# A change to a kernel

A Trainium2 kernel in Tile. Each change is traced through the code before it is run; then its result is given, and at the end why.

## The inputs

From the reference program:

~~~python
D_MODEL = 2048
BATCH = 1
SEQ = 256
DEPTH = 4
N_MIXERS = 3
EPS = 1e-6
BLOCK = 128
NEG_INF = -1e30
N_BUCKETS = 32
MAX_DISTANCE = 128
N_BIAS_HEADS = 32
MEM_LEN = 256
MEM_HEADS = 4
MEM_HEAD_DIM = 256
MEM_WIDTH = MEM_HEADS * MEM_HEAD_DIM
SELF_WIDTH = D_MODEL
BRANCH_WIDTH = SELF_WIDTH + MEM_WIDTH
A_HEADS = 16
A_Q_LORA = 1536
A_KV_LORA = 512
A_NOPE = 128
A_ROPE = 64
A_V = 128
ROPE_THETA = 10000.0
A_IN = A_Q_LORA + A_KV_LORA + A_ROPE + MEM_WIDTH + BRANCH_WIDTH
B_HEADS = N_BIAS_HEADS
B_KV_HEADS = 4
B_HEAD_DIM = 64
IDX_HEADS = 16
IDX_DIM = 64
IDX_TOPK_MAX = 256
B_IN = (B_HEADS * B_HEAD_DIM + 2 * B_KV_HEADS * B_HEAD_DIM + IDX_HEADS * IDX_DIM
        + IDX_DIM + IDX_HEADS + MEM_WIDTH + BRANCH_WIDTH)
C_HEADS = N_BIAS_HEADS
C_KV_HEADS = 4
C_HEAD_DIM = 64
WINDOW = 128
C_IN = C_HEADS * C_HEAD_DIM + 2 * C_KV_HEADS * C_HEAD_DIM + MEM_WIDTH + BRANCH_WIDTH
N_A = (DEPTH + 2) // 3
N_B = (DEPTH + 1) // 3
N_C = DEPTH // 3
_drawn_inputs = setup_inputs
def setup_inputs(seed: int = 0) -> dict:
    key = jax.random.key(seed)
    ks = jax.random.split(key, 16)
    nrm = jax.random.normal
    f32 = jnp.float32
    return {
        "x": nrm(ks[0], (BATCH, SEQ, D_MODEL), f32),
        "mem": nrm(ks[1], (BATCH, MEM_LEN, D_MODEL), f32),
        "norm_in": 1.0 + 0.02 * nrm(ks[2], (DEPTH, D_MODEL), f32),
        "final_norm": 1.0 + 0.02 * nrm(ks[3], (D_MODEL,), f32),
        "mem_norm": 1.0 + 0.02 * nrm(ks[4], (D_MODEL,), f32),
        "rel_bias": 0.2 * nrm(ks[5], (N_BUCKETS, N_BIAS_HEADS), f32),
        "w_in_a": nrm(ks[6], (N_A, D_MODEL, A_IN), f32) * D_MODEL ** -0.5,
        "a_q_norm": 1.0 + 0.02 * nrm(ks[7], (N_A, A_Q_LORA), f32),
        "w_uq": nrm(ks[8], (N_A, A_Q_LORA, A_HEADS * (A_NOPE + A_ROPE)), f32) * A_Q_LORA ** -0.5,
        "a_kv_norm": 1.0 + 0.02 * nrm(ks[9], (N_A, A_KV_LORA), f32),
        "w_ukv": nrm(ks[10], (N_A, A_KV_LORA, A_HEADS * (A_NOPE + A_V)), f32) * A_KV_LORA ** -0.5,
        "w_in_b": nrm(ks[11], (N_B, D_MODEL, B_IN), f32) * D_MODEL ** -0.5,
        "w_in_c": nrm(ks[12], (N_C, D_MODEL, C_IN), f32) * D_MODEL ** -0.5,
        "c_sinks": nrm(ks[13], (N_C, C_HEADS), f32),
        "w_mem_kv": nrm(ks[14], (DEPTH, D_MODEL, 2 * MEM_WIDTH), f32) * D_MODEL ** -0.5,
        "w_out": nrm(ks[15], (DEPTH, BRANCH_WIDTH, D_MODEL), f32) * BRANCH_WIDTH ** -0.5,
    }
def setup_inputs(seed=0):
    import zlib
    import numpy as np
    out = dict(_drawn_inputs(seed))
    spreads = {}
    factors = {'norm_in': 3.601,
     'final_norm': 2.943,
     'mem_norm': 8.0,
     'a_q_norm': 8.0,
     'a_kv_norm': 8.0,
     'c_sinks': 5.247}
    for name, (base, spread) in spreads.items():
        noise = np.random.default_rng([zlib.crc32(name.encode()), seed]).standard_normal(out[name].shape)
        drawn = base * np.exp(spread * noise) if base else spread * noise
        out[name] = __import__('jax').numpy.asarray(drawn.astype(out[name].dtype))
    for name, factor in factors.items():
        out[name] = (out[name] * factor).astype(out[name].dtype)
    return out
~~~

## The kernel

This version passes the check below.

~~~python
import math
from contextlib import ExitStack
import concourse.bass as bass
import concourse.tile as tile
from concourse import mybir
from concourse._compat import with_exitstack
F32 = mybir.dt.float32
F32R = mybir.dt.float32r
I32 = mybir.dt.int32
AF = mybir.ActivationFunctionType
OP = mybir.AluOpType
AX = mybir.AxisListType
P = 128
S = 256
D = 2048
EPS = 1e-6
NEG = -1e30
TAKEN = -3e38
BIG = 3e38
A_QL, A_KVL, A_ROPE, A_NOPE = 1536, 512, 64, 128
MEMW = 1024
ST = 2
N_TAB = 384
PQ, AUX, WR = 5, 3, 5
@with_exitstack
def kernel_body(ctx: ExitStack, tc: tile.TileContext, a: dict, out: bass.AP,
                             kinds=(0, 1, 2, 0)):
    nc = tc.nc
    depth = len(kinds)
    cst = ctx.enter_context(tc.tile_pool(name="cst", bufs=1))
    wp = ctx.enter_context(tc.tile_pool(name="wp", bufs=1))
    act = ctx.enter_context(tc.tile_pool(name="act", bufs=1))
    wk = ctx.enter_context(tc.tile_pool(name="wk", bufs=1))
    ps = ctx.enter_context(tc.tile_pool(name="ps", bufs=1, space=bass.MemoryType.PSUM))
    dr = ctx.enter_context(tc.tile_pool(name="dr", bufs=1, space=bass.MemoryType.DRAM))
    def misc(name, dt=F32):
        return ps.tile([P, 512], dt, name=name, tag="mp", bufs=4)
    def tmp(name, n=512, dt=F32):
        return wk.tile([P, n], dt, name=name, tag=f"t{n}", bufs=3)
    def small(name, n, dt=F32, bufs=None):
        return wk.tile([P, n], dt, name=name, tag=f"s{n}" if bufs is None else name,
                       bufs=bufs or 6)
    def f32(ap):
        return ap.bitcast(F32)
    def part_tile(dt=F32R):
        return wk.tile([P, 512], dt, name="hl", tag="hl", bufs=3)
    def copy_act(o, i, scale=1.0):
        nc.scalar.activation(o, i, AF.Copy, scale=scale)
    def split(hi, lo, src):
        copy_act(hi, src)
        nc.vector.tensor_sub(lo, src, f32(hi))
    x = [cst.tile([P, D], F32, name=f"x{t}") for t in range(2)]
    xin = a["x"].rearrange("b (t p) d -> t p (b d)", p=P)
    min_ = a["mem"].rearrange("b (t p) d -> t p (b d)", p=P)
    gvec = cst.tile([P, P], F32, name="gvec")
    nc.scalar.dma_start(gvec, a["l_norms"])
    def features(src, c, eng):
        q = act.tile([P, 4, S], F32, name="ft", tag="pq", bufs=PQ)
        for k in range(0, 4, 2):
            eng.dma_start(q[:, k:k + 2, :], src[:, 4 * c + k:4 * c + k + 2, :])
        return q
    mft = [features(a["l_mem"], c, nc.scalar) for c in range(2)]
    ident = cst.tile([P, P], F32, name="ident")
    nc.scalar.dma_start(ident, a["c_ident"])
    warm = small("warm", 2)
    nc.vector.memset(warm, 0.0)
    nc.scalar.activation(warm, warm, AF.Exp)
    identr = cst.tile([P, P], F32R, name="identr")
    nc.vector.tensor_copy(identr, ident)
    ones = cst.tile([P, P], F32, name="ones")
    nc.vector.memset(ones, 1.0)
    caus = cst.tile([P, S], F32, name="caus")
    cos = cst.tile([P, 2, A_ROPE], F32, name="cos")
    sin = cst.tile([P, 2, A_ROPE], F32, name="sin")
    nsink = cst.tile([P, 32], F32, name="nsink")
    def late_constants():
        for c in range(2):
            for t in range(2):
                cs = slice(c * 1024, (c + 1) * 1024)
                tc.keep_in_program_order(nc.sync.dma_start(x[t][:, cs], xin[t][:, cs]))
        tc.keep_in_program_order(nc.gpsimd.dma_start(caus, a["c_caus"]))
        tc.keep_in_program_order(nc.gpsimd.dma_start(cos, a["c_cos"].rearrange("(t p) d -> p t d", p=P)))
        tc.keep_in_program_order(nc.gpsimd.dma_start(sin, a["c_sin"].rearrange("(t p) d -> p t d", p=P)))
        sk = a["c_sinks"]
        tc.keep_in_program_order(nc.gpsimd.dma_start(
            nsink, bass.AP(tensor=sk.tensor, offset=sk.offset, ap=[[0, P], [1, 32]])))
        nc.vector.tensor_scalar(nsink, nsink, -1.0, None, op0=OP.mult)
    flat = [dr.tile([32, N_TAB], F32, name=f"flat{v}") for v in range(2)]
    tabs = [[dr.tile([P, 8, N_TAB], F32, name=f"tab{v}{g}") for g in range(4)] for v in range(2)]
    def bias_table(v):
        oh = wk.tile([32, N_TAB], F32, name="oh", tag="t512", bufs=3)
        nc.gpsimd.dma_start(oh, a["c_onehot"])
        rb = wk.tile([32, 32], F32, name="rb", tag="rb", bufs=1)
        nc.gpsimd.dma_start(rb, a["rel_bias"])
        mk = wk.tile([32, N_TAB], F32, name=f"mk{v}", tag="t512", bufs=3)
        nc.gpsimd.dma_start(mk, a["c_tabmask"][v])
        pt = misc("pt")
        nc.tensor.matmul(pt[:32, :N_TAB], rb, oh, start=True, stop=True)
        tb = act.tile([P, 2, 4, S], F32, name=f"tb{v}", tag="y", bufs=2)[:32, 0, :2, :].rearrange(
            "p a b -> p (a b)")[:, :N_TAB]
        nc.vector.tensor_add(tb, pt[:32, :N_TAB], mk)
        nc.gpsimd.dma_start(flat[v], tb)
    def table_copies(v, g):
        src = bass.AP(tensor=flat[v].tensor, offset=flat[v].offset + g * 8 * N_TAB,
                      ap=[[0, P], [1, 8 * N_TAB]])
        tc.keep_in_program_order(nc.gpsimd.dma_start(tabs[v][g].rearrange("p h n -> p (h n)"), src))
    def rsqrt_mean(dst, ssq, n):
        m = ssq.shape[-1]
        v = small("rv", m)
        nc.vector.tensor_scalar(v, ssq, 1.0 / n, EPS, op0=OP.mult, op1=OP.add)
        i0 = small("ri", m, I32)
        nc.vector.tensor_scalar(i0, v.bitcast(I32), 1, None, op0=OP.arith_shift_right)
        i1 = small("rj", m, I32)
        nc.vector.tensor_scalar(i1, i0, -1.0, float(0x5F3759DF), op0=OP.mult, op1=OP.add)
        y = i1.bitcast(F32)
        for it in range(3):
            u = small("ru", m)
            nc.vector.scalar_tensor_tensor(u, y, -0.5, y, op0=OP.mult, op1=OP.mult)
            w = small("rw", m)
            nc.vector.tensor_mul(w, u, v)
            y2 = dst if it == 2 else small("ry", m)
            nc.vector.scalar_tensor_tensor(y2, w, 1.5, y, op0=OP.add, op1=OP.mult)
            y = y2
    def spread(dst, cols):
        pr = misc("spr")
        for t in range(2):
            dg = wk.tile([P, S], F32, name="dg", tag="z", bufs=3)[:, :P]
            nc.vector.tensor_scalar(dg, ident, cols[:, t:t + 1], None, op0=OP.mult)
            nc.tensor.matmul(pr[:, t * P:(t + 1) * P], ones, dg, start=True, stop=True)
        nc.vector.tensor_copy(dst, pr[:, :S])
    def to_features(dst, t, src, gcol, n=4):
        tp = misc("tp")
        for j in range(n):
            nc.tensor.transpose(tp[:, j * P:(j + 1) * P], src[:, j * P:(j + 1) * P], ident)
        xg = tmp("xg")
        nc.vector.tensor_mul(xg[:, :n * P].rearrange("p (j c) -> p j c", j=n),
                             tp[:, :n * P].rearrange("p (j c) -> p j c", j=n),
                             gvec[:, gcol:gcol + n][:, :, None].to_broadcast([P, n, P]))
        sl = slice(t * P, (t + 1) * P)
        g3 = xg[:, :n * P].rearrange("p (j c) -> p j c", j=n)
        split(dst[:, 0, :n, sl], dst[:, 1, :n, sl], g3)
    def weighted_parts(dst, src, gcol):
        for k in range(4):
            g = gvec[:, gcol + k:gcol + k + 1]
            copy_act(dst[:, 0, k, :], src[:, k, :], scale=g)
            nc.vector.scalar_tensor_tensor(dst[:, 1, k, :], src[:, k, :], g, f32(dst)[:, 0, k, :],
                                           op0=OP.mult, op1=OP.subtract)
    def square_sum(col, src):
        junk = tmp("junk")
        nc.scalar.activation(junk[:, :src.shape[-1]], src, AF.Square, accum_out=col)
    def stage(w, k0, m, cols):
        n = cols[1] if len(cols) == 2 else cols[1] * cols[4]
        wr = wp.tile([P, ST * 512], F32, name="wr", tag="wr", bufs=WR)
        src = w[k0 * P:(k0 + m) * P, :].rearrange("(k p) n -> p k n", p=P)
        dst = wr[:, :m * n].rearrange("p (k n) -> p k n", k=m)
        if len(cols) == 2:
            nc.sync.dma_start(dst, src[:, :, cols[0]:cols[0] + n])
        else:
            c0, r, step, off, width = cols
            for k in range(m):
                nc.sync.dma_start(dst[:, k, :].rearrange("p (r c) -> p r c", r=r),
                                  src[:, k, c0:c0 + r * step].rearrange("p (r c) -> p r c", r=r)
                                  [:, :, off:off + width])
        return wr, n
    def parts_of(wr, c0, n):
        wh = wp.tile([P, 512], F32R, name="wh", tag="wh", bufs=3)
        wl = wp.tile([P, 512], F32R, name="wl", tag="wl", bufs=3)
        split(wh[:, :n], wl[:, :n], wr[:, c0:c0 + n])
        return wh, wl
    def rows_by(xt, kts, w, k0, cols, name, prepare=None):
        acc = [ps.tile([P, 512], F32, name=f"acc_{name}{t}", tag="acc", bufs=4) for t in range(2)]
        for s in range(0, kts, ST):
            m = min(ST, kts - s)
            wr, n = stage(w, k0 + s, m, cols)
            if prepare is not None and s % 4 == 0:
                prepare(s // 4)
            for k in range(m):
                wh, wl = parts_of(wr, k * n, n)
                q = xt[(s + k) // 4]
                for t in range(2):
                    xh, xl = (q[:, v, (s + k) % 4, t * P:(t + 1) * P] for v in range(2))
                    first, last = s + k == 0, s + k == kts - 1
                    nc.tensor.matmul(acc[t][:, :n], xh, wh[:, :n], start=first, stop=False)
                    nc.tensor.matmul(acc[t][:, :n], xh, wl[:, :n], start=False, stop=False)
                    nc.tensor.matmul(acc[t][:, :n], xl, wh[:, :n], start=False, stop=last)
        return acc
    def columns_by(xt, kts, w, k0, cols, name):
        acc = [ps.tile([P, 2, S], F32, name=f"acc_{name}{j}", tag="acc", bufs=4) for j in range(2)]
        for s in range(0, kts, 2 * ST):
            m = min(2 * ST, kts - s)
            wr, n = stage(w, k0 + s, m, cols)
            for k2 in range(0, m, 2):
                wh, wl = parts_of(wr, k2 * S, 2 * S)
                for k in range(2):
                    kt = s + k2 + k
                    q = xt[kt // 4]
                    first, last = kt == 0, kt == kts - 1
                    for j in range(2):
                        o = k * S + j * P
                        nc.tensor.matmul(acc[j], wh[:, o:o + P], q[:, :, kt % 4, :],
                                         start=first, stop=False)
                        nc.tensor.matmul(acc[j][:, 0, :], wl[:, o:o + P], q[:, 0, kt % 4, :],
                                         start=False, stop=last)
        return acc
    def total(acc, name="z"):
        z = wk.tile([P, S], F32, name=name, tag="z", bufs=3)
        copy_act(z, acc[:, 1, :])
        nc.vector.tensor_add(z, z, acc[:, 0, :])
        return z
    def head_parts(dst, acc):
        for j in range(2):
            copy_act(dst[:, 0, j, :], acc[j][:, 0, :])
            z = wk.tile([P, S], F32, name="zl", tag="z", bufs=3)
            nc.vector.tensor_sub(z, acc[j][:, 0, :], f32(dst)[:, 0, j, :])
            nc.vector.tensor_add(dst[:, 1, j, :], z, acc[j][:, 1, :])
    class Norm:
        def __init__(self, layer):
            self.layer = layer
            self.ss = small("xss", 8, bufs=2)
            self.at = []
        def chunk(self, c):
            q = act.tile([P, 2, 4, S], F32R, name="xT", tag="xT", bufs=4)
            self.at.append(q)
            if self.layer == 0:
                weighted_parts(q, features(a["l_x"], c, nc.sync), 64 + c * 4)
            for t in range(2):
                src = x[t][:, c * 512:(c + 1) * 512]
                if self.layer:
                    to_features(q, t, src, 64 + self.layer * 16 + c * 4)
                square_sum(self.ss[:, t * 4 + c:t * 4 + c + 1], src)
        def finish(self):
            s2 = small("xs2", 2)
            nc.vector.tensor_reduce(s2, self.ss.rearrange("p (t c) -> p t c", t=2), AX.X, OP.add)
            self.rstd = small("xr", 2, bufs=3)
            rsqrt_mean(self.rstd, s2, D)
            self.eighth = small("x8", 2, bufs=3)
            nc.vector.tensor_scalar(self.eighth, self.rstd, 0.125, None, op0=OP.mult)
            half = small("xh", 2)
            nc.vector.tensor_scalar(half, self.rstd, 0.5, None, op0=OP.mult)
            self.half = wk.tile([P, S], F32, name="half", tag="half", bufs=1)
            spread(self.half, half)
        def col(self, which, t):
            return getattr(self, which)[:, t:t + 1]
    mkT = [[dr.tile([P, 2, 2, S], F32R, name=f"mkT{i}{h}") for h in range(4)] for i in range(depth)]
    mv = [[dr.tile([P, 2, 2, 512], F32R, name=f"mv{i}{p}") for p in range(2)] for i in range(depth)]
    def memory():
        mrstd = cst.tile([P, 2], F32, name="mrstd")
        m16 = cst.tile([P, 2], F32, name="m16")
        mbc = act.tile([P, S], F32, name="mbc", tag="kr", bufs=1)
        mss = small("mss", 8, bufs=2)
        mT = [act.tile([P, 2, 4, S], F32R, name="mT", tag=f"big{c}") for c in range(4)]
        def prepare(c):
            if c < 2:
                mft.append(features(a["l_mem"], c + 2, nc.scalar))
            weighted_parts(mT[c], mft[c], c * 4)
        def row_scales():
            for c in range(4):
                q = act.tile([P, 2, 512], F32, name="mrow", tag="pq", bufs=PQ)
                for t in range(2):
                    tc.keep_in_program_order(
                        nc.sync.dma_start(q[:, t, :], min_[t][:, c * 512:(c + 1) * 512]))
                    square_sum(mss[:, t * 4 + c:t * 4 + c + 1], q[:, t, :])
            s2 = small("ms2", 2)
            nc.vector.tensor_reduce(s2, mss.rearrange("p (t c) -> p t c", t=2), AX.X, OP.add)
            rsqrt_mean(mrstd, s2, D)
            nc.vector.tensor_scalar(m16, mrstd, 0.0625, None, op0=OP.mult)
            spread(mbc, m16)
        def values(i, p_, acc):
            v = [act.tile([P, 2, 512], F32R, name="mv", tag="aux", bufs=AUX) for z in range(2)]
            for t in range(2):
                sc = mrstd[:, t:t + 1]
                copy_act(v[0][:, t, :], acc[t], scale=sc)
                nc.vector.scalar_tensor_tensor(v[1][:, t, :], acc[t], sc, f32(v[0])[:, t, :],
                                               op0=OP.mult, op1=OP.subtract)
            for z in range(2):
                nc.gpsimd.dma_start(mv[i][p_][:, z], v[z])
        def keys(i, h, acc):
            kT = act.tile([P, 2, 2, S], F32R, name="mkT", tag="pq", bufs=PQ)
            for j in range(2):
                z = total(acc[j])
                zs = wk.tile([P, S], F32, name="zs", tag="z", bufs=3)
                nc.vector.tensor_mul(zs, z, mbc)
                split(kT[:, 0, j, :], kT[:, 1, j, :], zs)
            nc.gpsimd.dma_start(mkT[i][h], kT)
        copies = [(v, g) for v in range(2) for g in range(4)]
        for i in range(depth):
            w = a["w_mem_kv"][i]
            for p_ in range(2):
                begins = i == p_ == 0
                acc = rows_by(mT, 16, w, 0, (MEMW + p_ * 512, 512), "mv", prepare if begins else None)
                if not begins:
                    values(i, p_, acc)
                for h in (2 * p_, 2 * p_ + 1):
                    acck = columns_by(mT, 16, w, 0, (h * 256, 256), "mk")
                    if begins and h == 0:
                        row_scales()
                        values(i, p_, acc)
                    keys(i, h, acck)
                if begins:
                    late_constants()
                step = 2 * i + p_
                if step == 0:
                    for c in range(4):
                        nm.chunk(c)
                    nm.finish()
                    bias_table(0)
                    bias_table(1)
                for c in copies[:2 if step == 1 else 1]:
                    table_copies(*c)
                copies = copies[2 if step == 1 else 1:]
    def transposed(dst, srcs):
        for i0 in range(0, len(srcs), 4):
            i1 = min(len(srcs), i0 + 4)
            tp = misc("tr", F32R)
            for i in range(i0, i1):
                nc.tensor.transpose(tp[:, (i - i0) * P:(i - i0 + 1) * P], srcs[i], identr)
            copy_act(dst(i0, i1), f32(tp)[:, :(i1 - i0) * P].rearrange("p (j c) -> p j c", c=P))
    def gate(nm, w, c0):
        gT = act.tile([P, 4, S], F32, name="gT", tag="gT", bufs=2)
        for h in range(2):
            acc = columns_by(nm.at, 16, w, 0, (c0 + h * S, S), "g")
            for j in range(2):
                z = total(acc[j])
                hz = wk.tile([P, S], F32, name="hz", tag="z", bufs=3)
                nc.vector.tensor_mul(hz, z, nm.half)
                th = wk.tile([P, S], F32, name="th", tag="e", bufs=4)
                nc.scalar.activation(th, hz, AF.Tanh)
                nc.vector.scalar_tensor_tensor(gT[:, 2 * h + j, :], th, 1.0, hz, op0=OP.add, op1=OP.mult)
        return gT
    def gated(y, o, gT, j):
        yt = tmp("yt")
        nc.vector.tensor_mul(yt, o, gT[:, j:j + 2, :].rearrange("p a b -> p (a b)"))
        y3 = yt.rearrange("p (a b) -> p a b", a=2)
        split(y[:, 0, j:j + 2, :], y[:, 1, j:j + 2, :], y3)
    def normalized(e, r, n):
        copy_act(e[:, :n], e[:, :n], scale=r)
    def weights_T(es, blocks):
        tp = misc("ptp")
        for i, (b, k) in enumerate(blocks):
            nc.tensor.transpose(tp[:, i * P:(i + 1) * P], es[b][:, k * P:(k + 1) * P], ident)
        return tp
    def attend(o, v, pT):
        nc.tensor.matmul(o, v[0], pT[:, :S], start=True, stop=False)
        nc.tensor.matmul(o[:, P:], v[1], pT[:, S:S + P], start=False, stop=True)
    def masked_softmax(score, bias, scale=None, nsk=None):
        es = []
        mn, sm = small("mn", 2), small("sm", 2)
        for b in range(2):
            n = (b + 1) * P
            sp = score(b)
            u = wk.tile([P, S], F32, name="u", tag="e", bufs=4)
            bi = bias(b, n)
            if b == 0:
                nc.vector.tensor_add(u[:, :n], sp[:, n:2 * n], bi)
                bi = u[:, :n]
            nc.vector.tensor_tensor_reduce(u[:, :n], sp[:, :n], bi, -1.0,
                                           nsk if nsk is not None else BIG,
                                           op0=OP.add, op1=OP.min, accum_out=mn[:, b:b + 1])
            e = wk.tile([P, S], F32, name="e", tag="e", bufs=4)
            if scale is None:
                nc.scalar.activation(e[:, :n], u[:, :n], AF.Exp, bias=mn[:, b:b + 1], scale=-1.0,
                                     accum_out=sm[:, b:b + 1])
            else:
                ms = small("ms", 2)
                nc.vector.tensor_mul(ms[:, :1], mn[:, b:b + 1], scale[0][:, b:b + 1])
                nc.scalar.activation(e[:, :n], u[:, :n], AF.Exp, bias=ms[:, :1],
                                     scale=scale[1][:, b:b + 1], accum_out=sm[:, b:b + 1])
            es.append(e)
        r = small("rc", 2)
        if nsk is not None:
            d = small("sd", 2)
            nc.vector.tensor_scalar(d, mn, nsk, None, op0=OP.subtract)
            e2 = small("se", 2)
            nc.scalar.activation(e2, d, AF.Exp)
            s3 = small("sa", 2)
            nc.vector.tensor_add(s3, sm, e2)
            nc.vector.reciprocal(r, s3)
        else:
            nc.vector.reciprocal(r, sm)
        for b in range(2):
            normalized(es[b], r[:, b:b + 1], (b + 1) * P)
        return weights_T(es, [(0, 0), (1, 0), (1, 1)])
    def memory_project(nm, i, w, mq0, g0, part):
        kT, qT = [], []
        v = [act.tile([P, 2, 512], F32R, name="mvr", tag="aux", bufs=AUX) for z in range(2)]
        for z in range(2):
            nc.gpsimd.dma_start(v[z], mv[i][part][:, z])
        for h in range(2):
            k = act.tile([P, 2, 2, S], F32R, name="mkr", tag="pq", bufs=PQ)
            nc.gpsimd.dma_start(k, mkT[i][2 * part + h])
            kT.append(k)
            acc = columns_by(nm.at, 16, w, 0, (mq0 + part * 512 + h * 256, 256), "mq")
            q = act.tile([P, 2, 2, S], F32R, name="mqT", tag="pq", bufs=PQ)
            head_parts(q, acc)
            qT.append(q)
        return nm, kT, v, qT, gate(nm, w, g0 + 2048 + part * 512)
    def memory_attend(nm, kT, v, qT, gT):
        y = act.tile([P, 2, 4, S], F32R, name="y", tag="y", bufs=2)
        for h in range(2):
            es = []
            mn, sm = small("mn", 2), small("sm", 2)
            for b in range(2):
                sp = misc("msp")
                qs = slice(b * P, (b + 1) * P)
                seq = [(qT[h][:, u, k, qs], kT[h][:, v_, k, :])
                       for k in range(2) for u, v_ in ((0, 0), (0, 1), (1, 0))]
                for n_, (l, r_) in enumerate(seq):
                    nc.tensor.matmul(sp[:, :S], l, r_, start=n_ == 0, stop=n_ == len(seq) - 1)
                nc.vector.tensor_reduce(mn[:, b:b + 1], sp[:, :S], AX.X, OP.max, negate=True)
                ms = small("ms", 2)
                nc.vector.tensor_mul(ms[:, :1], mn[:, b:b + 1], nm.col("rstd", b))
                e = wk.tile([P, S], F32, name="e", tag="e", bufs=4)
                nc.scalar.activation(e, sp[:, :S], AF.Exp, bias=ms[:, :1], scale=nm.col("rstd", b),
                                     accum_out=sm[:, b:b + 1])
                es.append(e)
            r = small("rc", 2)
            nc.vector.reciprocal(r, sm)
            for b in range(2):
                normalized(es[b], r[:, b:b + 1], S)
            tp = weights_T(es, [(0, 0), (1, 0), (0, 1), (1, 1)])
            pH, pL = (wk.tile([P, 512], F32R, name="pT", tag="pT", bufs=2) for z in range(2))
            split(pH, pL, tp)
            o = misc("mo")
            for j in range(2):
                c = (2 * h + j) * P
                seq = [(v[z][:, t, c:c + P], p_[:, t * S:(t + 1) * S])
                       for t in range(2) for z, p_ in ((0, pH), (0, pL), (1, pH))]
                for n_, (l, r_) in enumerate(seq):
                    nc.tensor.matmul(o[:, j * S:(j + 1) * S], l, r_, start=n_ == 0, stop=n_ == 5)
            gated(y, o, gT, 2 * h)
        return y
    def rope(dst, src, t, n):
        cb = cos[:, t, None, :].to_broadcast([P, n, A_ROPE])
        q = A_ROPE // 2
        rot = wk.tile([P, 4, A_ROPE], F32, name="rot", tag="rot", bufs=1)[:, :n]
        nc.vector.tensor_mul(rot[:, :, :q], src[:, :, q:], sin[:, t, None, :q].to_broadcast([P, n, q]))
        nc.vector.tensor_mul(rot[:, :, q:], src[:, :, :q], sin[:, t, None, q:].to_broadcast([P, n, q]))
        nc.vector.tensor_mul(dst, src, cb)
        nc.vector.tensor_add(dst, dst, rot)
    class Latent:
        def __init__(self, nm, i, j):
            self.nm, self.i, self.j = nm, i, j
            self.w = a["w_in_a"][j]
            self.mq0 = A_QL + A_KVL + A_ROPE
            self.g0 = self.mq0 + MEMW
        def first(self):
            nm, w, j = self.nm, self.w, self.j
            self.cT = [act.tile([P, 2, 4, S], F32R, name=f"cT{c}", tag=f"big{c}")
                       for c in range(4)]
            acc1 = rows_by(nm.at, 16, w, 0, (A_QL, 288), "kva")
            rows_ = act.tile([P, 2, 512], F32, name="ckv", tag="aux", bufs=AUX)
            for t in range(2):
                copy_act(rows_[:, t, :288], acc1[t][:, :288], scale=nm.col("rstd", t))
            acc2 = rows_by(nm.at, 16, w, 0, (A_QL + 288, 288), "kvb")
            ks = small("kss", 2, bufs=2)
            self.kr = act.tile([P, 2, S], F32R, name="kr", tag="kr", bufs=1)
            for t in range(2):
                copy_act(rows_[:, t, 288:], acc2[t][:, :224], scale=nm.col("rstd", t))
                square_sum(ks[:, t:t + 1], rows_[:, t, :])
                raw = wk.tile([P, S], F32, name="krw", tag="z", bufs=3)
                copy_act(raw[:, :A_ROPE], acc2[t][:, 224:288], scale=nm.col("rstd", t))
                kr = wk.tile([P, 1, A_ROPE], F32, name="krr", tag="krr", bufs=1)
                rope(kr, raw[:, None, :A_ROPE], t, 1)
                hl = wk.tile([P, 2, 2, A_ROPE], F32R, name="krh", tag="krh", bufs=1)
                for d in range(2):
                    split(hl[:, 0, d, :], hl[:, 1, d, :], kr[:, 0, :])
                transposed(lambda i0, i1: self.kr[:, i0:i1, t * P:(t + 1) * P],
                           [hl[:, v_].rearrange("p a b -> p (a b)") for v_ in range(2)])
            kvr = small("kvr", 2, bufs=3)
            rsqrt_mean(kvr, ks, A_KVL)
            for t in range(2):
                copy_act(rows_[:, t, :], rows_[:, t, :], scale=kvr[:, t:t + 1])
                to_features(self.cT[3], t, rows_[:, t, :], 56 + j * 4)
            sq = wk.tile([P, S], F32, name="cqs", tag="sco0", bufs=1)
            for c in range(6):
                acc = columns_by(nm.at, 16, w, 0, (c * 256, 256), "cq")
                for m in range(2):
                    n = 2 * c + m
                    z = total(acc[m])
                    s1 = sq if n == 0 else wk.tile([P, S], F32, name="cq1", tag="e", bufs=4)
                    nc.scalar.activation(s1, z, AF.Square)
                    if n:
                        nc.vector.tensor_add(sq, sq, s1)
                    gc = gvec[:, 32 + j * 12 + n:33 + j * 12 + n]
                    hi, lo = (self.cT[n // 4][:, v, n % 4, :] for v in range(2))
                    copy_act(hi, z, scale=gc)
                    nc.vector.scalar_tensor_tensor(lo, z, gc, f32(hi), op0=OP.mult, op1=OP.subtract)
            pr = misc("cqp")
            for t in range(2):
                nc.tensor.matmul(pr[:, t:t + 1], sq[:, t * P:(t + 1) * P], ones[:, :1], start=True, stop=True)
            s1 = small("cs1", 2)
            nc.vector.tensor_mul(s1, pr[:, :2], nm.rstd)
            s2 = small("cs2", 2)
            nc.vector.tensor_mul(s2, s1, nm.rstd)
            qn = small("qr", 2)
            rsqrt_mean(qn, s2, A_QL)
            qr = small("qx", 2)
            nc.vector.tensor_mul(qr, qn, nm.rstd)
            self.scale = small("qs", 2, bufs=2), small("qsn", 2, bufs=2)
            for z, sg in zip(self.scale, (1.0, -1.0)):
                nc.vector.tensor_scalar(z, qr, sg * (A_NOPE + A_ROPE) ** -0.5, None, op0=OP.mult)
        def project(self, g):
            j = self.j
            wq, wkv = a["w_uq"][j], a["w_ukv"][j]
            qn, kn = [], []
            qr = act.tile([P, 4, S], F32R, name="qrT", tag="aux", bufs=AUX)
            v = act.tile([P, 2, 512], F32, name="va", tag="aux", bufs=AUX)
            acc = rows_by(self.cT[:3], 12, wq, 0, (g * 768, 4, 192, A_NOPE, A_ROPE), "qr")
            for t in range(2):
                rr = wk.tile([P, 4, A_ROPE], F32, name="qrr", tag="z", bufs=3)
                rope(rr, acc[t][:, :S].rearrange("p (h d) -> p h d", h=4), t, 4)
                rs = wk.tile([P, 4, 2, A_ROPE], F32R, name="qrs", tag="qrs", bufs=1)
                split(rs[:, :, 0, :], rs[:, :, 1, :], rr)
                transposed(lambda i0, i1: qr[:, i0:i1, t * P:(t + 1) * P],
                           [rs[:, h].rearrange("p a b -> p (a b)") for h in range(4)])
            for half in range(2):
                acc = columns_by(self.cT[:3], 12, wq, 0, (g * 768 + half * 384, 2, 192, 0, A_NOPE), "qn")
                q = act.tile([P, 2, 2, S], F32R, name="qn", tag="pq", bufs=PQ)
                head_parts(q, acc)
                qn.append(q)
            for half in range(2):
                acc = columns_by(self.cT[3:], 4, wkv, 0, (g * 1024 + half * 512, 2, 256, 0, A_NOPE), "kn")
                k = act.tile([P, 2, 2, S], F32R, name="kn", tag="pq", bufs=PQ)
                head_parts(k, acc)
                kn.append(k)
            acc = rows_by(self.cT[3:], 4, wkv, 0, (g * 1024, 4, 256, A_NOPE, A_NOPE), "va")
            for t in range(2):
                copy_act(v[:, t, :], acc[t])
            return qn, qr, kn, v, gate(self.nm, self.w, self.g0 + g * 512)
        def attend(self, qn, qr, kn, v, gT):
            y = act.tile([P, 2, 4, S], F32R, name="y", tag="y", bufs=2)
            for h in range(4):
                def score(b):
                    sp = misc("sp")
                    qs = slice(b * P, (b + 1) * P)
                    q, k, z = qn[h // 2], kn[h // 2], h % 2
                    if b == 0:
                        seq = [(q[:, 0, z, qs], k[:, :, z, :P]), (q[:, 1, z, qs], k[:, :, z, :P]),
                               (qr[:, h, qs], self.kr[:, :, :P])]
                    else:
                        seq = [(q[:, 0, z, qs], k[:, 0, z, :]), (q[:, 0, z, qs], k[:, 1, z, :]),
                               (q[:, 1, z, qs], k[:, 0, z, :]),
                               (qr[:, h, qs], self.kr[:, 0, :]), (qr[:, h, qs], self.kr[:, 1, :])]
                    for n_, (l, r_) in enumerate(seq):
                        nc.tensor.matmul(sp[:, :S], l, r_, start=n_ == 0, stop=n_ == len(seq) - 1)
                    return sp
                tp = masked_softmax(score, lambda b, n: caus[:, S - n:], self.scale)
                pT = wk.tile([P, 512], F32, name="pT", tag="pT", bufs=2)
                copy_act(pT[:, :3 * P], tp[:, :3 * P])
                if h % 2 == 0:
                    o = misc("o")
                attend(o[:, (h % 2) * S:(h % 2 + 1) * S],
                       [v[:, t, h * P:(h + 1) * P] for t in range(2)], pT)
                if h % 2 == 1:
                    gated(y, o, gT, h - 1)
            return y
    class Grouped:
        def __init__(self, nm, i, sparse):
            self.nm, self.i, self.sparse = nm, i, sparse
            self.w = a["w_in_b"][0] if sparse else a["w_in_c"][0]
            self.kv0 = 2048
            self.mq0 = 2560 + (1104 if sparse else 0)
            self.g0 = self.mq0 + MEMW
        def first(self):
            nm, w = self.nm, self.w
            acc = rows_by(nm.at, 16, w, 0, (self.kv0, 512), "kv")
            self.k = act.tile([P, 4, 2, S], F32R, name="kd", tag="big0")
            vs = act.tile([P, 4, S], F32, name="vs", tag="aux", bufs=AUX)
            self.v, self.sel = vs[:, :2, :], vs[:, 2:, :]
            for t in range(2):
                sc = nm.col("rstd", t)
                self.dup(lambda i0, i1: self.k.rearrange("p g v s -> p (g v) s")
                         [:, i0:i1, t * P:(t + 1) * P], acc[t][:, :S], sc, 4)
                copy_act(self.v[:, t, :], acc[t][:, S:], scale=sc)
            if self.sparse:
                self.select()
            self.vz = [act.tile([P, 2, 9 * 64], F32R, name="vz", tag=f"big{1 + z}") for z in range(2)]
            for z in range(2):
                nc.gpsimd.memset(f32(self.vz[z]), 0.0)
            for t in range(2):
                hi, lo = (self.vz[z][:, t, 64:].rearrange("p (g c) -> p g c", c=P)[:, :, :64] for z in range(2))
                split(hi, lo, self.v[:, t, :].rearrange("p (g c) -> p g c", c=64))
        def dup(self, dst, src, sc, n):
            s3 = src.rearrange("p (g d) -> p g d", g=n)
            for g0 in range(0, n, 2):
                m = min(2, n - g0)
                hl = part_tile()[:].rearrange("p (g v e d) -> p g v e d", g=2, v=2, e=2)
                for d in range(2):
                    copy_act(hl[:, :m, 0, d, :], s3[:, g0:g0 + m], scale=sc)
                    nc.vector.scalar_tensor_tensor(hl[:, :m, 1, d, :], s3[:, g0:g0 + m], sc,
                                                   f32(hl)[:, :m, 0, d, :], op0=OP.mult, op1=OP.subtract)
                transposed(lambda i0, i1: dst(2 * g0 + i0, 2 * g0 + i1),
                           [hl[:, g, v].rearrange("p a b -> p (a b)")
                            for g in range(m) for v in range(2)])
        def stacked(self, dst, src, sc, n):
            s3 = src.rearrange("p (g d) -> p g d", g=n)
            for g0 in range(0, n, 4):
                hl = part_tile()[:].rearrange("p (g v d) -> p g v d", g=4, v=2)
                copy_act(hl[:, :, 0, :], s3[:, g0:g0 + 4], scale=sc)
                nc.vector.scalar_tensor_tensor(hl[:, :, 1, :], s3[:, g0:g0 + 4], sc, f32(hl)[:, :, 0, :],
                                               op0=OP.mult, op1=OP.subtract)
                transposed(lambda i0, i1: dst(g0 + i0, g0 + i1),
                           [hl[:, g].rearrange("p a b -> p (a b)") for g in range(4)])
        def select(self):
            nm, w = self.nm, self.w
            iqT = [act.tile([P, 8, S], F32R, name="iqT", tag=f"big{1 + z}") for z in range(2)]
            ikd = act.tile([P, 2, S], F32R, name="ikd", tag="kr", bufs=1)
            iw = small("iw", 32, bufs=2)
            h0 = 0
            for n in (8, 4, 4):
                cols = n * 64 + (80 if h0 == 12 else 0)
                acc = rows_by(nm.at, 16, w, 0, (2560 + h0 * 64, cols), "iq")
                for t in range(2):
                    sc = nm.col("rstd", t)
                    sl = slice(t * P, (t + 1) * P)
                    self.stacked(lambda i0, i1: iqT[h0 // 8][:, h0 % 8 + i0:h0 % 8 + i1, sl],
                                 acc[t][:, :n * 64], sc, n)
                    if h0 == 12:
                        self.dup(lambda i0, i1: ikd[:, i0:i1, sl], acc[t][:, 256:320], sc, 1)
                        copy_act(iw[:, t * 16:(t + 1) * 16], acc[t][:, 320:336], scale=sc)
                h0 += n
            nc.vector.tensor_scalar(iw, iw, 0.25, None, op0=OP.mult)
            for b in range(2):
                n = (b + 1) * P
                sco = [wk.tile([P, S], F32, name=f"sco{z}", tag=f"sco{z}", bufs=1) for z in range(2)]
                cur = 0
                for h in range(16):
                    sp = misc("isp")
                    for v in range(2):
                        nc.tensor.matmul(sp[:, :S], iqT[h // 8][:, h % 8, b * P:(b + 1) * P], ikd[:, v, :],
                                         start=v == 0, stop=v == 1)
                    rl = wk.tile([P, S], F32, name="rl", tag="e", bufs=4)
                    nc.scalar.activation(rl[:, :n], sp[:, :n], AF.Relu, scale=0.125)
                    c = iw[:, b * 16 + h:b * 16 + h + 1]
                    if h == 0:
                        nc.vector.tensor_scalar(sco[0][:, :n], rl[:, :n], c, None, op0=OP.mult)
                    else:
                        nc.vector.scalar_tensor_tensor(sco[1 - cur][:, :n], rl[:, :n], c,
                                                       sco[cur][:, :n], op0=OP.mult, op1=OP.add)
                        cur = 1 - cur
                nc.vector.tensor_add(sco[1 - cur][:, :n], sco[cur][:, :n], caus[:, S - n:])
                cur = 1 - cur
                for it in range(8):
                    m8 = small("m8", 8)
                    nc.vector.max(m8, sco[cur][:, :n])
                    nc.vector.match_replace(sco[1 - cur][:, :n], m8, sco[cur][:, :n], TAKEN)
                    cur = 1 - cur
                nc.vector.tensor_scalar(self.sel[:, b, :n], sco[cur][:, :n], -2e38, NEG,
                                        op0=OP.is_gt, op1=OP.mult)
        def project(self, g):
            nm = self.nm
            acc = rows_by(nm.at, 16, self.w, 0, (g * 512, 512), "q")
            q = [act.tile([P, 4, S], F32R, name="qS", tag="pq", bufs=PQ) for z in range(2)]
            for t in range(2):
                self.stacked(lambda i0, i1: q[i0 // 4][:, :, t * P:(t + 1) * P], acc[t],
                             nm.col("eighth", t), 8)
            bm = act.tile([P, 8, S], F32, name="bm", tag="big3")
            tab = tabs[0 if self.sparse else 1][g]
            nc.gpsimd.dma_start(bm, bass.AP(tensor=tab.tensor, offset=tab.offset + 127,
                                            ap=[[8 * N_TAB - 1, P], [N_TAB, 8], [1, S]]))
            return g, q, bm, gate(nm, self.w, self.g0 + g * 512)
        def attend(self, g, q, bm, gT):
            y = act.tile([P, 2, 4, S], F32R, name="y", tag="y", bufs=2)
            for h in range(8):
                def score(b):
                    sp = misc("sp")
                    qb = q[h // 4][:, h % 4, b * P:(b + 1) * P]
                    if b == 0:
                        nc.tensor.matmul(sp[:, :S], qb, self.k[:, g, :, :P], start=True, stop=True)
                    else:
                        for v in range(2):
                            nc.tensor.matmul(sp[:, :S], qb, self.k[:, g, v, :],
                                             start=v == 0, stop=v == 1)
                    return sp
                def bias(b, n):
                    bh = bm[:, h, S - n:]
                    if not self.sparse:
                        return bh
                    bs = wk.tile([P, S], F32, name="bs", tag="e", bufs=4)
                    nc.vector.tensor_add(bs[:, :n], bh, self.sel[:, b, :n])
                    return bs[:, :n]
                nsk = None if self.sparse else nsink[:, g * 8 + h:g * 8 + h + 1]
                tp = masked_softmax(score, bias, None, nsk)
                pH, pL = wk.tile([P, 512], F32R, name="pT", tag="pT", bufs=2), part_tile()
                split(pH[:, :3 * P], pL[:, :3 * P], tp[:, :3 * P])
                if h % 4 == 0:
                    o = misc("o")
                c0 = (h // 2 % 2) * S
                v0 = g * P + (64 if h % 2 == 0 else 0)
                for t in range(2):
                    ks = slice(t * S, t * S + S - t * P)
                    for n_, (z, p_) in enumerate(((0, pH), (0, pL), (1, pH))):
                        nc.tensor.matmul(o[:, c0 + t * P:c0 + S], self.vz[z][:, t, v0:v0 + P], p_[:, ks],
                                         start=h % 2 == t == n_ == 0, stop=h % 2 == t == 1 and n_ == 2)
                if h % 4 == 3:
                    gated(y, o, gT, (h // 4) * 2)
            return y
    nm = Norm(0)
    memory()
    for i in range(depth):
        kind = kinds[i]
        mixer = Latent(nm, i, kinds[:i].count(0)) if kind == 0 else Grouped(nm, i, kind == 1)
        mixer.first()
        nxt = Norm(i + 1) if i + 1 < depth else None
        def w_out(part, y, last):
            for c in range(4):
                acc = rows_by([y], 4, a["w_out"][i], part * 4, (c * 512, 512), "wo")
                for t in range(2):
                    xs = x[t][:, c * 512:(c + 1) * 512]
                    nc.vector.tensor_add(xs, xs, acc[t])
                if last and nxt is not None:
                    nxt.chunk(c)
                if last and nxt is None:
                    for t in range(2):
                        xs = x[t][:, c * 512:(c + 1) * 512]
                        square_sum(f4[:, t * 4 + c:t * 4 + c + 1], xs)
                        nc.vector.tensor_mul(xg[t][:, c * 512:(c + 1) * 512], xs, fg[:, c * 512:(c + 1) * 512])
        if nxt is None:
            f4 = small("fs4", 8, bufs=1)
        pending = None
        order = [4, 0, 1, 2, 3, 5]
        for n_, part in enumerate(order):
            if part >= 4:
                y = memory_attend(*memory_project(nm, i, mixer.w, mixer.mq0, mixer.g0, part - 4))
            else:
                y = mixer.attend(*mixer.project(part))
            if pending is not None:
                w_out(*pending, False)
            pending = (part, y)
        if nxt is None:
            fg = act.tile([P, D], F32, name="fg", tag="big2")
            fn = a["final_norm"]
            nc.gpsimd.dma_start(fg, bass.AP(tensor=fn.tensor, offset=fn.offset, ap=[[0, P], [1, D]]))
            xg = [act.tile([P, D], F32, name="xg", tag=f"big{t}") for t in range(2)]
        w_out(*pending, True)
        if nxt is not None:
            nxt.finish()
            nm = nxt
    ss = small("fss", 2)
    nc.vector.tensor_reduce(ss, f4.rearrange("p (t c) -> p t c", t=2), AX.X, OP.add)
    fr = small("fr", 2)
    rsqrt_mean(fr, ss, D)
    ov = out.rearrange("b (t p) d -> t p (b d)", p=P)
    for c in range(2):
        for t in range(2):
            cs = slice(c * 1024, (c + 1) * 1024)
            if t == 0:
                nc.vector.tensor_scalar(xg[t][:, cs], xg[t][:, cs], fr[:, t:t + 1], None, op0=OP.mult)
                nc.sync.dma_start(ov[t][:, cs], xg[t][:, cs])
            else:
                copy_act(xg[t][:, cs], xg[t][:, cs], scale=fr[:, t:t + 1])
                nc.scalar.dma_start(ov[t][:, cs], xg[t][:, cs])
def _constants():
    import numpy as np
    f = np.float32
    ident = np.eye(P, dtype=f)
    rel = np.maximum(255 - np.arange(N_TAB), 0)
    nf = np.maximum(rel, 1).astype(f)
    large = 16 + (np.log(nf / f(16)) / f(math.log(8.0)) * f(16)).astype(np.int32)
    bucket = np.where(rel < 16, rel, np.minimum(large, 31))
    onehot = (bucket[None, :] == np.arange(32)[:, None]).astype(f)
    r = 255 - np.arange(N_TAB)
    m0 = np.where(r < 0, f(NEG), f(0))
    m1 = np.where((r < 0) | (r >= 128), f(NEG), f(0))
    tabmask = np.stack([np.broadcast_to(m, (32, N_TAB)) for m in (m0, m1)]).astype(f)
    q, k = np.arange(P)[:, None], np.arange(S)[None, :]
    caus = np.where(k > q + P, f(NEG), f(0)).astype(f)
    inv = f(1.0) / (f(10000.0) ** (np.arange(0, A_ROPE, 2, dtype=f) / f(A_ROPE)))
    ang = np.arange(S, dtype=f)[:, None] * inv[None, :].astype(f)
    c, s = np.cos(ang).astype(f), np.sin(ang).astype(f)
    return {"c_ident": ident, "c_onehot": onehot, "c_tabmask": tabmask, "c_caus": caus,
            "c_cos": np.concatenate([c, c], 1), "c_sin": np.concatenate([-s, s], 1)}
def _laid_out(inputs):
    import numpy as np
    def features(v):
        return np.asarray(v)[0].T.reshape(D // P, P, S).transpose(1, 0, 2)
    norms = np.zeros((P, P), np.float32)
    for name, o in (("mem_norm", 0), ("a_q_norm", 32), ("a_kv_norm", 56), ("norm_in", 64)):
        v = np.asarray(inputs[name]).reshape(-1, P)
        norms[o:o + len(v)] = v
    return {"l_x": features(inputs["x"]), "l_mem": features(inputs["mem"]), "l_norms": norms.T}
_INS = ["x", "mem", "final_norm", "rel_bias", "w_in_a", "w_uq",
        "w_ukv", "w_in_b", "w_in_c", "c_sinks", "w_mem_kv", "w_out"]
def kernel(**inputs):
    import numpy as _np
    import concourse.bacc as _bacc
    import concourse.tile as _tile
    from concourse import mybir as _mybir
    from concourse.bass_utils import run_bass_kernel_spmd as _run
    nc = _bacc.Bacc("TRN2", target_bir_lowering=False, num_devices=1)
    arrays, args = {}, {}
    for name, v in ([(n, inputs[n]) for n in _INS] + list(_laid_out(inputs).items())
                    + list(_constants().items())):
        v = _np.ascontiguousarray(v)
        arrays[f"in_{name}_dram"] = v
        args[name] = nc.dram_tensor(f"in_{name}_dram", v.shape, _mybir.dt.from_np(v.dtype),
                                    kind="ExternalInput").ap()
    out = nc.dram_tensor("out_0_dram", (1, S, D), _mybir.dt.float32, kind="ExternalOutput").ap()
    with _tile.TileContext(nc, schedule_with_timeline_sim=True) as tc:
        kernel_body(tc, args, out)
    r = _run(nc, [arrays], core_ids=[0])
    return r.results[0]["out_0_dram"]
~~~

## The check

Each version is built for the chip and then run in the instruction-level simulator with its race detector on. The run must end, and the outputs must be finite and agree with the reference within bounds. A version can fail by a data race, a semaphore race, a deadlock, NaN or inf, wrong values, a read of memory that it has not written, or a refusal by the build. The simulator fills memory that was never written with NaN and refuses most reads of bytes that still belong to an earlier tile. Tile gives a tile its slot at its first write; tiles of one tag take their slots in the order in which the code first writes them, while other ready work may be reordered; a deadlock over slots is found when the kernel is built. The race detector takes semaphore waits and drains, with what follows from them, as order. Queue order serves between TensorE's matmuls and transposes, except in the row-tile case below; on another engine it does not order a compute instruction's write after an earlier compute instruction's read, whatever the distance. It also counts as data races, when nothing orders them, two engines on one PSUM bank and 32-partition quadrant, reads included; two matmuls from different row tiles of one tiling mode into one bank and quadrant; and two Pool instructions in which different Q7 cores both read or both write the same 16 partitions, the cores being counted from each operand's start partition. A wait on an engine's compute instruction covers its earlier compute instructions. Most reads of SBUF or PSUM bytes last written under another tensor's name are refused, padding included.

## Change 1, to the kernel above

~~~diff
--- before.py
+++ after.py
@@ -53,31 +53,30 @@
     xin = a["x"].rearrange("b (t p) d -> t p (b d)", p=P)
     min_ = a["mem"].rearrange("b (t p) d -> t p (b d)", p=P)
     gvec = cst.tile([P, P], F32, name="gvec")
-    nc.scalar.dma_start(gvec, a["l_norms"])
-    def features(src, c, eng):
+    tc.keep_in_program_order(nc.sync.dma_start(gvec, a["l_norms"]))
+    def features(src, c):
         q = act.tile([P, 4, S], F32, name="ft", tag="pq", bufs=PQ)
         for k in range(0, 4, 2):
-            eng.dma_start(q[:, k:k + 2, :], src[:, 4 * c + k:4 * c + k + 2, :])
+            tc.keep_in_program_order(
+                nc.sync.dma_start(q[:, k:k + 2, :], src[:, 4 * c + k:4 * c + k + 2, :]))
         return q
-    mft = [features(a["l_mem"], c, nc.scalar) for c in range(2)]
+    mft = [features(a["l_mem"], 0)]
     ident = cst.tile([P, P], F32, name="ident")
-    nc.scalar.dma_start(ident, a["c_ident"])
     warm = small("warm", 2)
     nc.vector.memset(warm, 0.0)
     nc.scalar.activation(warm, warm, AF.Exp)
     identr = cst.tile([P, P], F32R, name="identr")
-    nc.vector.tensor_copy(identr, ident)
     ones = cst.tile([P, P], F32, name="ones")
     nc.vector.memset(ones, 1.0)
     caus = cst.tile([P, S], F32, name="caus")
     cos = cst.tile([P, 2, A_ROPE], F32, name="cos")
     sin = cst.tile([P, 2, A_ROPE], F32, name="sin")
     nsink = cst.tile([P, 32], F32, name="nsink")
+    def first_rows(c):
+        for t in range(2):
+            cs = slice(c * 512, (c + 1) * 512)
+            tc.keep_in_program_order(nc.sync.dma_start(x[t][:, cs], xin[t][:, cs]))
     def late_constants():
-        for c in range(2):
-            for t in range(2):
-                cs = slice(c * 1024, (c + 1) * 1024)
-                tc.keep_in_program_order(nc.sync.dma_start(x[t][:, cs], xin[t][:, cs]))
         tc.keep_in_program_order(nc.gpsimd.dma_start(caus, a["c_caus"]))
         tc.keep_in_program_order(nc.gpsimd.dma_start(cos, a["c_cos"].rearrange("(t p) d -> p t d", p=P)))
         tc.keep_in_program_order(nc.gpsimd.dma_start(sin, a["c_sin"].rearrange("(t p) d -> p t d", p=P)))
@@ -194,13 +193,14 @@
                 for k in range(2):
                     kt = s + k2 + k
                     q = xt[kt // 4]
-                    first, last = kt == 0, kt == kts - 1
                     for j in range(2):
                         o = k * S + j * P
                         nc.tensor.matmul(acc[j], wh[:, o:o + P], q[:, :, kt % 4, :],
-                                         start=first, stop=False)
+                                         start=kt == 0, stop=False)
+                    for j in range(2):
+                        o = k * S + j * P
                         nc.tensor.matmul(acc[j][:, 0, :], wl[:, o:o + P], q[:, 0, kt % 4, :],
-                                         start=False, stop=last)
+                                         start=False, stop=kt == kts - 1)
         return acc
     def total(acc, name="z"):
         z = wk.tile([P, S], F32, name=name, tag="z", bufs=3)
@@ -222,7 +222,7 @@
             q = act.tile([P, 2, 4, S], F32R, name="xT", tag="xT", bufs=4)
             self.at.append(q)
             if self.layer == 0:
-                weighted_parts(q, features(a["l_x"], c, nc.sync), 64 + c * 4)
+                weighted_parts(q, features(a["l_x"], c), 64 + c * 4)
             for t in range(2):
                 src = x[t][:, c * 512:(c + 1) * 512]
                 if self.layer:
@@ -250,16 +250,22 @@
         mss = small("mss", 8, bufs=2)
         mT = [act.tile([P, 2, 4, S], F32R, name="mT", tag=f"big{c}") for c in range(4)]
         def prepare(c):
-            if c < 2:
-                mft.append(features(a["l_mem"], c + 2, nc.scalar))
+            if c < 3:
+                mft.append(features(a["l_mem"], c + 1))
+            if c == 1:
+                tc.keep_in_program_order(nc.sync.dma_start(ident, a["c_ident"]))
+                nc.vector.tensor_copy(identr, ident)
             weighted_parts(mT[c], mft[c], c * 4)
-        def row_scales():
+        def memory_rows(c):
+            q = act.tile([P, 2, 512], F32, name="mrow", tag="pq", bufs=PQ)
+            for t in range(2):
+                tc.keep_in_program_order(
+                    nc.sync.dma_start(q[:, t, :], min_[t][:, c * 512:(c + 1) * 512]))
+            return q
+        def row_scales(mrow):
             for c in range(4):
-                q = act.tile([P, 2, 512], F32, name="mrow", tag="pq", bufs=PQ)
                 for t in range(2):
-                    tc.keep_in_program_order(
-                        nc.sync.dma_start(q[:, t, :], min_[t][:, c * 512:(c + 1) * 512]))
-                    square_sum(mss[:, t * 4 + c:t * 4 + c + 1], q[:, t, :])
+                    square_sum(mss[:, t * 4 + c:t * 4 + c + 1], mrow[c][:, t, :])
             s2 = small("ms2", 2)
             nc.vector.tensor_reduce(s2, mss.rearrange("p (t c) -> p t c", t=2), AX.X, OP.add)
             rsqrt_mean(mrstd, s2, D)
@@ -288,23 +294,27 @@
             for p_ in range(2):
                 begins = i == p_ == 0
                 acc = rows_by(mT, 16, w, 0, (MEMW + p_ * 512, 512), "mv", prepare if begins else None)
-                if not begins:
+                if begins:
+                    mrow = [memory_rows(c) for c in range(4)]
+                else:
                     values(i, p_, acc)
                 for h in (2 * p_, 2 * p_ + 1):
                     acck = columns_by(mT, 16, w, 0, (h * 256, 256), "mk")
                     if begins and h == 0:
-                        row_scales()
+                        row_scales(mrow)
                         values(i, p_, acc)
                     keys(i, h, acck)
                 if begins:
                     late_constants()
                 step = 2 * i + p_
                 if step == 0:
-                    for c in range(4):
-                        nm.chunk(c)
-                    nm.finish()
                     bias_table(0)
                     bias_table(1)
+                if 2 <= step < 6:
+                    first_rows(step - 2)
+                    nm.chunk(step - 2)
+                if step == 6:
+                    nm.finish()
                 for c in copies[:2 if step == 1 else 1]:
                     table_copies(*c)
                 copies = copies[2 if step == 1 else 1:]
~~~

### Trace

1. The diff, hunk by hunk.
 - `gvec` load moves from the scalar queue to sync, kept in program order.
 - `features` loses `eng`; its two loads go on sync in program order (tag "pq", 5 slots).
 - `mft` starts with one chunk instead of two.
 - The `ident` load and the `identr` copy move into `prepare(1)`.
 - The loads of `x` leave `late_constants`; `first_rows(c)` loads 512 columns of both `x` tiles.
 - `columns_by`: the wl matmuls run after both wh matmuls, over `acc[0]` and `acc[1]`.
 - `prepare` fetches chunk c+1 for c<3.
 - `memory_rows` loads "mrow" (tag "pq") directly after the first `rows_by`; `row_scales` only reads it.
 - `nm.chunk(c)` moves from step 0 to steps 2 to 5, `nm.finish()` to step 6.

2. `gvec`: written by one DMA on sync, first read in `weighted_parts(mT[0], ...)` inside `prepare(0)`. The write precedes the read in the code, and Tile tracks it as a RAW edge. Shape [128,128] F32 into `cst`, unchanged. Closed.

3. `ident` and `identr`: who reads them before `prepare(1)`? `rows_by` calls `prepare(s // 4)` when `s % 4 == 0`; s runs 0,2,4,...,14, so c = 0 at s=0, 1 at s=4, 2 at s=8, 3 at s=12. Between s=0 and s=4 there are `stage`, `parts_of`, `weighted_parts` and matmuls on `acc`; none names `ident`. The first readers are `spread(mbc, m16)` in `row_scales`, after the whole `rows_by`. `prepare` is passed only when `begins`, so the load is issued once. `identr` first serves `transposed` in the layers. Closed.

4. `mft` indices. Start: `mft` holds chunk 0. prepare(0) appends chunk 1 and uses `mft[0]`; prepare(1) appends 2, uses 1; prepare(2) appends 3, uses 2; prepare(3) appends nothing, uses 3. Every index exists.

5. Slots of "pq", five. First writes in code order: ft0, ft1, ft2, ft3, mrow0, mrow1, mrow2, mrow3, then the `kT` tiles of `keys`. ft0 to ft3 and mrow0 take five. mrow1 needs ft0 released, which happens after `weighted_parts(mT[0])`; mrow2 needs ft1, mrow3 needs ft2. All those releases depend on ScalarE and VectorE work that comes earlier in code. Then `kT` of keys(0,0) needs ft3 (released by prepare(3)), and the next `kT` needs mrow0, released by `square_sum`, which is coded in `row_scales` before `keys`.

 Could a program-order edge on sync close a cycle? Sync carries the `stage` loads as well. mrow1's DMA waits for `weighted_parts(mT[0], mft[0])`, which needs ft0 and gvec, both issued earlier on sync. The mrow loads are coded after all `stage` loads of that `rows_by`, and the `wr` slots of those need only parts from earlier stages. ft1's load is coded after the stage load for s=0; ft2's after s=4's. The s=4 stage needs one of five `wr` slots: it is the third `wr` tile, free. s=8's stage is the fifth, s=10's the sixth, needing tile 1 split into `wh`/`wl`. Those rotate over 3 slots released by matmuls at kt=0,1,..., which need mT[0], from ft0. Nothing earlier needs something later. The order is acyclic.

6. `acc` has four slots. Before: mv's 2 acc live while `columns_by` takes 2 more, until `values` after `row_scales`. The new code keeps that: `values(i, p_, acc)` after the h=0 columns, before `keys`. h=1's `columns_by` needs two slots, the mv ones, released by `values`, which needs `mrstd`, from the mrow rows. mrow needs no acc. `spread` uses tag "mp". Closed.

7. `columns_by` reorder. A tile [P,2,S] F32 is 2 KiB, one bank; acc[0] and acc[1] are two banks. For kt=0, `acc[j]` wh matmul with `start=True` writes 512 columns: `q[:, :, kt % 4, :]` gives 2x256. Then the wl matmul adds to columns 0..255 of that bank, bits set. Between them lies only the other bank's matmul. Does acc[1]'s start clear acc[0]'s bits? The Trainium skill's PSUM page says the zero region is the bank holding the output, so no. kt=1: wh start=False adds, wl adds. kt=15: the last wl carries stop=True for each j. In the original, `first`/`last` had the same values. `o` is recomputed identically. For fp32r weights the matmul loads them itself; order changes no sum beyond rounding: per bank the sequence is still wh, wl, wh, wl. Identical.

8. `x` rows. `first_rows(c)` loads columns c*512..c*512+511 of x[0] and x[1]; c = 0..3 covers 2048. `step` is 2i+p_ with depth 4, so 0..7; steps 2,3,4,5 give c=0..3 and step 6 runs `finish`. Each `chunk(c)` reads the slice in `square_sum(self.ss[:, t*4+c...], src)` right after its load. Later readers of x, the `w_out` additions, come after `memory()`. All columns are written.

9. `nm.chunk` at steps 2 to 5: the ft tile of `features(a["l_x"], c)` takes "pq" amid `kT` tiles; each has a terminating reader, `weighted_parts` or the GpSimd store, so slots rotate. xT has 4 slots and only four tiles before layer 0. ft's sync load waits for a `kT` store, which depends on columns already loaded by earlier `stage` calls. No cycle.

 `nm.ss` is `small("xss", 8, bufs=2)`, allocated at Norm(0); its eight columns are t*4+c, all written before `finish`. Does `small` tag s2 suffer? Names rotate six deep; `rsqrt_mean` has `v` live through y2 while ri, rj, ru, rw, ru... pass.

10. Testing that rotation: for m=2, rsqrt_mean allocates rv, ri, rj, ru, rw, ry, ru, rw, ry, ru, rw in tag s2. rv is read by each `tensor_mul(w, u, v)`; its last is in it=2, at the tenth allocation's step. The seventh allocation (second `ru`) needs rv's slot if slots rotate strictly; slots from a free pool can instead be ri's, already free. The function body is untouched, and its surroundings: `finish` has s2 before it and `half` after, `warm` earlier. In `finish` the live set is s2, rv, then few others, below six. `xr`, `x8` are own tags. `half` is read by `spread` at once. Closed by live count.

11. `spread` in `nm.finish` at step 6 uses `ident`, `ones`, "mp" and tag "z": `dg` slices, released by matmuls. `self.half` has one slot, first written here; the next Norm's `finish` waits for `gate` readers, as coded order permits. The `mbc` tile on tag "kr" is read by `keys` to step 7, and Latent's `kr` follows. "aux" and "y" are untouched: `bias_table` still at step 0, writing `flat` before `table_copies`.

12. `late_constants` now only uses the gpsimd queue; `nsink` scaling follows its load. `caus`, `cos`, `sin` readers come after memory(). SBUF: no new tag or size, so space is unchanged. DMA on sync of [128,512] into x is legal; `c_ident` has a full AP.

13. Forecast: the riskiest access is the early mrow fill of recycled "pq" slots behind program-order sync loads; each slot's release comes from `weighted_parts` coded earlier, so it closes. A pass is expected; a residual chance lies with a scheduling deadlock.

Verdict before the run: it passes the check (chance of passing: 86 in 100).

### Result

The version passed the check. It also gave the right result on a Trainium2 chip.

## Why change 1 passed

A near version produced NaN or inf:

~~~text
NonfiniteError: flat0_90 has 393216 nan elements, 100%
~~~

From that version to this one:

~~~diff
--- before.py
+++ after.py
@@ -308,5 +308,5 @@
                     late_constants()
                 step = 2 * i + p_
-                if step == 1:
+                if step == 0:
                     bias_table(0)
                     bias_table(1)
~~~

The place that the near version breaks is the order of `bias_table` and `table_copies`. At step 0 the same pass runs `for c in copies[:2 if step == 1 else 1]:`, so `table_copies(0, 0)` already reads `flat[0]`. The line `if step == 0:` ahead of it calls `bias_table(0)`, whose `nc.gpsimd.dma_start(flat[v], tb)` fills all 32 x 384 elements first. Tile tracks that write as a dependence of the later read. Change 1 takes `nm.chunk` and `nm.finish` out of this block but leaves the two table calls there.

The near version differs only in `if step == 1:`. The code then traces the first table copy before any write of `flat[0]`, so no dependence can make it wait. The message matches: the copy reads `[[0, P], [1, 8 * N_TAB]]`, 128 x 8 x 384 = 393216 elements, 100% NaN, under the name `flat0_90`. The rule, from the check's text, is that memory never written holds NaN.

The other moves also hold. `ident` is loaded in `prepare(1)` before its copy to `identr`, each `first_rows` precedes its `nm.chunk`, and the two `acc` tiles in `columns_by` are separate 2 KiB banks, so one start does not clear the other's bits.

The trace in hindsight. Step 11 decided it: "`bias_table` still at step 0, writing `flat` before `table_copies`". It is stated in one clause, without the step-0 copy count.

Step 3 is false in "The first readers are `spread(mbc, m16)`": `nc.vector.tensor_copy(identr, ident)` in `prepare(1)` reads `ident` first, directly after its load.

Step 10 is false in "at the tenth allocation's step": rv's last read is the `tensor_mul` that writes the third `rw`, the eleventh allocation listed.

Neither changes the outcome. The pass settles the residual doubt in step 13 about a deadlock; steps 5 and 9 had already found no cycle over the "pq" slots and the sync order.

To carry over. When work is moved between the steps of an unrolled loop, check for each DRAM scratch tensor that its write is traced before the first read of it, counting the reads made at step 0.
